# A change to a kernel

A Trainium2 kernel in raw Bass. Each change is traced through the code before it is run; then its result is given, and at the end why.

## The inputs

From the reference program:

~~~python
D_MODEL = 1024
BATCH = 1
SEQ = 256
DEPTH = 2
N_META = 16
N_A_LAYERS = DEPTH // 2
N_B_LAYERS = DEPTH - N_A_LAYERS
N_HEADS = 8
HEAD_DIM = D_MODEL // N_HEADS
N_KV_HEADS = 2
GROUP = N_HEADS // N_KV_HEADS
ROPE_THETA = 500000.0
IDX_HEADS = 4
IDX_DIM = 64
INDEX_TOPK = 256
Q_BLOCK = 128
PEER_HEADS = 8
PEER_QUERY_DIM = 256
PEER_HALF = PEER_QUERY_DIM // 2
N_KEYS = 128
N_EXPERTS = N_KEYS * N_KEYS
PEER_TOPK = 16
PEER_CHUNK = 128
RMS_EPS = 1e-6
A_Q = N_HEADS * HEAD_DIM
A_K = N_KV_HEADS * HEAD_DIM
A_V = N_KV_HEADS * HEAD_DIM
A_QI = IDX_HEADS * IDX_DIM
A_KI = IDX_DIM
A_WI = IDX_HEADS
A_COLS = A_Q + A_K + A_V + A_QI + A_KI + A_WI
A_SPLITS = [A_Q, A_Q + A_K, A_Q + A_K + A_V, A_Q + A_K + A_V + A_QI, A_Q + A_K + A_V + A_QI + A_KI]
kernel_name = "yoco_dsa_stickbreak_peer_meta"
_drawn_inputs = setup_inputs
def setup_inputs(seed: int = 0) -> dict:
    key = jax.random.key(seed)
    ks = jax.random.split(key, 20)
    f32 = jnp.float32
    hd = N_HEADS * HEAD_DIM
    def nrm(k, shape, scale):
        return jax.random.normal(k, shape, f32) * scale
    def gain(k, shape):
        return 1.0 + 0.02 * jax.random.normal(k, shape, f32)
    return {
        "x": nrm(ks[0], (BATCH, SEQ, D_MODEL), 1.0),
        "meta_tokens": nrm(ks[1], (N_META, D_MODEL), 1.0),
        "a_norm": gain(ks[2], (N_A_LAYERS, D_MODEL)),
        "a_w_in": nrm(ks[3], (N_A_LAYERS, D_MODEL, A_COLS), D_MODEL ** -0.5),
        "a_q_norm": gain(ks[4], (N_A_LAYERS, HEAD_DIM)),
        "a_k_norm": gain(ks[5], (N_A_LAYERS, HEAD_DIM)),
        "a_w_o": nrm(ks[6], (N_A_LAYERS, hd, D_MODEL), hd ** -0.5),
        "kv_norm": gain(ks[7], (D_MODEL,)),
        "kv_w": nrm(ks[8], (D_MODEL, 2 * N_KV_HEADS * HEAD_DIM), D_MODEL ** -0.5),
        "b_norm": gain(ks[9], (N_B_LAYERS, D_MODEL)),
        "b_w_q": nrm(ks[10], (N_B_LAYERS, D_MODEL, hd), D_MODEL ** -0.5),
        "b_w_o": nrm(ks[11], (N_B_LAYERS, hd, D_MODEL), hd ** -0.5),
        "ffn_norm": gain(ks[12], (DEPTH, D_MODEL)),
        "peer_w_q": nrm(ks[13], (DEPTH, D_MODEL, PEER_HEADS * PEER_QUERY_DIM), D_MODEL ** -0.5),
        "peer_subkeys": nrm(ks[14], (DEPTH, 2, N_KEYS, PEER_HALF), PEER_HALF ** -0.5),
        "peer_u": nrm(ks[15], (DEPTH, N_EXPERTS, D_MODEL), D_MODEL ** -0.5),
        "peer_v": nrm(ks[16], (DEPTH, N_EXPERTS, D_MODEL), 0.1),
    }
def setup_inputs(seed=0):
    import zlib
    import numpy as np
    out = dict(_drawn_inputs(seed))
    spreads = {}
    factors = {'a_q_norm': 8.0, 'a_k_norm': 8.0, 'kv_norm': 4.544, 'b_norm': 8.0, 'ffn_norm': 5.525}
    for name, (base, spread) in spreads.items():
        noise = np.random.default_rng([zlib.crc32(name.encode()), seed]).standard_normal(out[name].shape)
        drawn = base * np.exp(spread * noise) if base else spread * noise
        out[name] = __import__('jax').numpy.asarray(drawn.astype(out[name].dtype))
    for name, factor in factors.items():
        out[name] = (out[name] * factor).astype(out[name].dtype)
    return out
~~~

## The kernel

This version passes the check below. Parts that the changes do not touch are left out, as marked.

~~~python
from contextlib import ExitStack
import concourse.bass as bass
from concourse import mybir
F32 = mybir.dt.float32
U32 = mybir.dt.uint32
ALU = mybir.AluOpType
ACT = mybir.ActivationFunctionType
AX = mybir.AxisListType
P = 128
D = 1024
KC = D // P
META = 16
# ... lines 13 to 17 left out
HEADS = 8
# ... lines 19 to 40 left out
XC = META + P
class Chain:
    def __init__(self, eng, sem):
        self.eng, self.sem, self.n = eng, sem, 0
# ... lines 45 to 52 left out
def build(nc, x, meta, a_norm, a_w_in, a_q_norm, a_k_norm, a_w_o, kv_norm, kv_w, b_norm, b_w_q, b_w_o,
# ... lines 54 to 56 left out
    with ExitStack() as ctx:
        def sb(name, cols, dt=F32, rows=P):
            return ctx.enter_context(nc.sbuf_tensor(name, [rows, cols], dt))
        def sem(name):
            return ctx.enter_context(nc.semaphore(name))
        bank = ctx.enter_context(nc.psum_tensor("banks", [P, 8, 512], F32))
# ... lines 63 to 68 left out
        hx = hx_t[:, :].rearrange("p (i d) -> p i d", d=D)
        x1_t = sb("x_norm_T", KC * XC)
        xT = x1_t[:, :].rearrange("p (c n) -> p c n", n=XC)
        x2_t = sb("kv_norm_T", KC * XC)
        xT2 = x2_t[:, :].rearrange("p (c n) -> p c n", n=XC)
        qt_t = sb("queries_T", 2 * 4 * XC)
        QT = qt_t[:, :].rearrange("p (s m n) -> p s m n", s=2, n=XC)
        qm_t = sb("meta_queries_T", 2 * P)
        QM = qm_t[:, :].rearrange("p (c m) -> p c m", c=2)
        s_t = sb("scores", 9 * 2 * P)
        S0 = s_t[:, :].rearrange("p (h k) -> p h k", k=2 * P)
        xr_t = sb("x_rows", TILES * D)
        XR = xr_t[:, :].rearrange("p (i d) -> p i d", d=D)
# ... lines 82 to 88 left out
        SC, WK = e_t[:, 0:T], e_t[:, T:2 * T]
        R4 = r_t.rearrange("p (h k) -> p h k", k=T)
        C4 = R4
        q_t = [sb("q_T0", HEADS * META), sb("q_T1", HEADS * P), sb("q_T2", HEADS * P)]
        qT = [a[:, :].rearrange("p (h n) -> p h n", h=HEADS) for a in q_t]
# ... lines 94 to 97 left out
        oT = [a[:, :].rearrange("p (h n) -> p h n", h=HEADS) for a in o_t]
        oT = [oT[0], oT[1], oT[1]]
# ... lines 100 to 104 left out
        XH = sb("x_norm", D)
# ... lines 106 to 131 left out
        XSEL = sb("tokens_of_rows", META)
# ... lines 133 to 161 left out
        U_LATE = [wb_t[:, D * k:D * k + D] for k in range(WB)]
        V_LATE = [hx[:, 0, :], XR[:, 0, :], q_t[1][:, :], q_t[2][:, :], x2_t[:, 0:D], grow[:, :], XH[:, :], o_t[1][:, :]]
        s_x = [sem(f"s_x{i}") for i in range(TILES)]
        s_small = sem("s_small")
# ... lines 166 to 172 stand in the diff
        s_h0s = sem("s_h0s")
        s_h0S = sem("s_h0S")
        s_ev = sem("s_ev")
# ... lines 176 to 188 left out
        s_xh = sem("s_xh")
        s_xhT = sem("s_xhT")
        s_xT = sem("s_xT")
        s_proj = sem("s_proj")
# ... lines 193 to 198 left out
        s_qk = sem("s_qk")
# ... lines 200 to 213 left out
        s_pv = sem("s_pv")
        s_oT = sem("s_oT")
        s_wo = sem("s_wo")
        s_res = sem("s_res")
# ... lines 218 to 223 left out
        s_s = sem("s_s")
        s_S = sem("s_S")
# ... lines 226 to 228 left out
        s_dots = sem("s_dots")
# ... lines 230 to 237 left out
        NORM = {("a", 1): 0, ("a", 0): 1, ("a", 2): 2, ("f0", 1): 3, ("f0", 0): 4, ("f0", 2): 5,
                ("b", 0): 6, ("b", 1): 7, ("f1", 1): 8, ("b", 2): 9, ("f1", 2): 10}
        XTC = [2, 4, 6, 8, 10, 12, 14, 18, 20, 24, 26]
        GAIN = {"a": 0, "kv": 1, "b": 2, "f0": 3, "f1": 4}
        PARTS = {p: n + 1 for n, p in enumerate(((1, "x"), (0, "x"), (0, "k"), (1, "k"), (1, "qa"), (1, "qb"),
                                                 (2, "x"), (2, "k"), (2, "q"), (0, "q")))}
        EVICTED = {p: n + 1 for n, p in enumerate(((1, "x"), (0, "x"), (1, "qa"), (1, "qb"), (2, "x"), (2, "q"), (0, "q")))}
        COPIED = {0: 1, 1: 2, 2: 3}
        NORMED = {p: n + 1 for n, p in enumerate(((0, "k"), (1, "k"), (1, "qa"), (1, "qb"), (2, "k"), (2, "q"), (0, "q")))}
        INDEXED = {1: 1, 0: 2, 2: 3}
        TURNED = {p: n + 1 for n, p in enumerate(("x", "k", (1, "qa"), (1, "qb"), (2, "x"), (2, "k"), (2, "q"), (0, "q")))}
        WITH_Q = {(1, "qa"): 1, (1, "qb"): 2, (2, "q"): 3, (0, "q"): 4}
# ... lines 250 to 263 stand in the diff
        for _l, _i, _n in ((0, 1, 4), (0, 2, 4), (0, 0, 1), (1, 1, 4), (1, 2, 4)):
# ... lines 265 to 276 stand in the diff
                _place, _sem, _n, _ = BLOCKS[KEPT_FROM[_b]]
                BLOCKS.append((_place, _sem, _n, None))
                continue
            _until = {v: k for k, v in KEPT_FROM.items()}.get(_b, _b)
            if _b in KEPT_IN:
                _place, _sem = KEPT_IN[_b]
                _before = None
            else:
                _before, _k = slots.pop(slots.index(min(slots)))
                slots.append((_until, _k))
                _place, _sem = wb_t[:, D * _k:D * _k + D], s_wb[_k]
# ... lines 288 to 293 stand in the diff
        def turn_bank(l, i, g, j):
            return 2 - 2 * g + j if (l, i) == (0, 1) else (0, 4, 5)[j]
        def pv_bank(l, i, g):
# ... lines 297 to 309 left out
        def first_block(l, i, kind):
            at = {"wo": 0, "pq": 8} if l == 0 else {"kv": 0, "bq": 4, "wo": 12, "pq": 20}
            return STEPS[l, i] + at[kind]
        GROUPS = ([(0, 1, j) for j in range(8)] + [(0, 0, 0)] + [(0, 2, j) for j in range(8)] +
# ... lines 314 to 317 left out
        for _m in range(1, NG):
# ... lines 319 to 321 left out
        def place_of(r, slot0, first, late, landed):
# ... lines 323 to 325 left out
            turn, j = divmod(r - first, RING + len(late))
# ... lines 327 to 329 left out
            return ring[:, slot, :], s_ld[slot], 16 * (first // RING + turn + 1)
        def row_before(r, first, late):
            return r - RING if r < first else r - RING - len(late) if r >= first + len(late) else -1
        def u_place(r):
            return place_of(r, 0, U_FROM, U_LATE, s_lu)
# ... lines 335 to 341 stand in the diff
        X_ROWS = {(0, 1): 1, (0, 0): 2, (0, 2): 3, (1, 1): 4, (1, 2): 5}
        def half_work(l, i, g, slots):
            return [(k, name, l, i, g) for k, name in zip(slots, ("logits", "soft_a", "soft_b", "turn", "turned", "pv"))] + \
                ([(slots[2] + 1, "soft_c", l, i, g), (slots[2] + 2, "soft_d", l, i, g)] if l else [])
        def norm_work(k, kind, i):
            return [(k, "norm", kind, i), (k + 1, "xhT", kind, i), (k + 2, "xT", kind, i)]
        def blocks_work(name, what, blocks, slots):
            return [(k, name, *what, m) for m, k in zip(blocks, slots, strict=True)]
        def attention_a():
            wo, pq = ("wo", (0, 2)), ("pq", (0, 2))
            return ([(2, "pj", 2, "q"), (9, "pj", 0, "q")] +
                    [(k, "pick", 2, range(r, r + 1)) for k, r in zip((9, 10, 11, 12), range(4, 8))] +
# ... lines 354 to 381 stand in the diff
                work.setdefault(GROUPS[first + slot // 16], []).append((slot % 16, *what))
        def gaps(steps, n, slot):
            for k, name, *what in work.get(GROUPS[n], ()):
# ... lines 385 to 388 left out
        def _(sp):
            sp.dma_start(hx[:, 1, :], x[0, 0:P, :]).then_inc(s_x[1], 16)
            w_rows = a_w_in[0].rearrange("(c p) n -> p c n", p=P)
            def w_in(k, part):
                a, z = PCOLS[part]
                for hf in range(2):
                    c = slice(4 * hf, 4 * hf + 4)
                    w = w_q[:, c, a:z] if a < Q_COLS else w_r[:, c, a - Q_COLS:z - Q_COLS]
                    sp.dma_start(w, w_rows[:, c, a:z]).then_inc(s_win[2 * k + hf], 16)
            for n, g in enumerate((a_norm[0], kv_norm, b_norm[0], ffn_norm[0], ffn_norm[1])):
                sp.dma_start(g_rows[8 * n:8 * n + 8, :], g.rearrange("(c p) -> c p", p=P)).then_inc(s_small, 16)
            w_in(0, "x")
            sp.dma_start(sk_rows, peer_subkeys.rearrange("l c k d -> k (l c) d")).then_inc(s_sk, 16)
            sp.dma_start(hx[:META, 0, :], meta).then_inc(s_x[0], 16)
            for k, part in enumerate(("x", "k", "qa", "qb")):
                if k:
                    w_in(k, part)
                if part == "x":
                    sp.dma_start(RO[:META, 0, :], rope[0:META, :]).then_inc(s_rope, 16)
                    sp.dma_start(RO[:, 1:3, :], rope[META:T, :].rearrange("(i p) c -> p i c", p=P)).then_inc(s_rope, 16)
                    sp.dma_start(qg[:, :], a_q_norm.broadcast_to([P, P])).then_inc(s_rope, 16)
                    sp.dma_start(kg[:, :], a_k_norm.broadcast_to([P, P])).then_inc(s_rope, 16)
                if part == "k":
                    sp.dma_start(hx[:, 2, :], x[0, P:2 * P, :]).then_inc(s_x[2], 16)
            sp.dma_start(grow[:, :], ffn_norm[0:1].broadcast_to([P, D])).then_inc(s_grow, 16)
# ... lines 414 to 439 stand in the diff
            for i in (1, 2):
                sp.wait_ge(s_fin, FIN[1, i])
                sp.dma_start(out[0, (i - 1) * P:i * P, :], hx[:, i, :]).then_inc(s_out, 16)
            sp.wait_ge(s_out, 32)
        @block.gpsimd
        def _(pool):
# ... lines 446 to 461 left out
            pool.affine_select(out=BIAS0[:META, :], in_=BIAS0[:META, :], compare_op=ALU.is_ge,
                               fill=NEG, base=0, pattern=[[-1, META]], channel_multiplier=1).then_inc(s_const, 1)
# ... lines 464 to 466 left out
            pool.sem_inc(s_const, 1)
# ... lines 468 to 471 left out
            def u_rows_of(n, k):
                if k == 0:
                    pool.wait_ge(s_ids, n + 1)
                    if n == 0:
                        pool.wait_ge(s_proj, PARTS[2, "k"])
                r = 16 * n + k
                if r == U_FROM:
                    pool.wait_ge(s_wbu, len(STREAM))
                if row_before(r, U_FROM, U_LATE) >= 0:
                    pool.wait_ge(s_dots, row_before(r, U_FROM, U_LATE) + 1)
                gather(u_rows, IDS[n % 4], k, *u_place(r)[:2])
            def v_rows_of(n, k):
                if n == 0 and k < RING:
                    if k < RING - 1:
                        pool.wait_ge(s_wqu, k + 1)
                    else:
# ... lines 488 to 494 stand in the diff
                    pool.wait_ge(s_vused, row_before(r, V_FROM, V_LATE) + 1)
                gather(v_rows, IDS[n % 4], k, *v_place(r)[:2])
            for s in range(16 * NG + LAG):
# ... lines 498 to 502 left out
        def _(act):
            c = Chain(act, s_actc)
            A = act.activation
            def norm(kind, i):
# ... lines 507 to 515 left out
                else:
                    act.wait_ge(s_res, WO_CHUNK[0 if kind == "f0" else 1, i or 2] + 2)
                A(XH[:n, :], hx[:n, i, :], ACT.Square, accum_out=SSQ[:n, k:k + 1]).then_inc(s_ssq, 1)
# ... lines 519 to 521 left out
                A(XH[:n, :], hx[:n, i, :], ACT.Copy, scale=RS[:n, k:k + 1]).then_inc(s_xh, 1)
            def project(i, part):
                n, b, pj = NT[i], PBANK[i, part], PJ[i, part]
                act.wait_ge(s_proj, PARTS[i, part])
                if part == "q":
                    src, own = bank[:n, b:b + 2, :].rearrange("p b (h d) -> p (b h) d", d=P), hs if i else hs0
# ... lines 528 to 530 left out
                elif part == "k":
                    A(pj[:n, 8:10, :], bank[:n, b, 0:256].rearrange("p (h d) -> p h d", d=P), ACT.Copy)
                    A(V[:n, i, :], bank[:n, b, 256:512], ACT.Copy).then_inc(s_pjd, 1)
# ... lines 534 to 545 left out
            def qk(i, part):
                n, h0, h1 = NT[i], *HEAD_RANGE[part]
                act.wait_ge(s_hms, NORMED[i, part])
                own = hs0 if (i, part) == (0, "q") else hs
                A(own[:n, 20 + h0:20 + h1], own[:n, h0:h1], ACT.Sqrt).then_inc(s_hroot, 1)
            def qk_out(i, part):
                n, (h0, h1) = NT[i], HEAD_RANGE[part]
                act.wait_ge(s_qkT, TURNED[i, part])
                if part in ("qa", "qb"):
                    src = bank[:, 4 if part == "qa" else 5, :].rearrange("p (h n) -> p h n", n=n)
                else:
                    src = bank[:, 0:2, :].rearrange("p b (h n) -> p (b h) n", n=n) if n == P else \
                        bank[:, 0, :8 * n].rearrange("p (h n) -> p h n", n=n)
                A(qT[i][:, h0:h1, :], src, ACT.Copy).then_inc(s_qk, 1)
            def select(i):
                n, keys = NT[i], KEYS[i]
                act.wait_ge(s_idx, i)
                if i == 1:
                    src = bank[:n, 0:2, :].rearrange("p b (t k) -> p t b k", k=256)[:, :, :, :keys]
                    A(R4[:n, :, :keys].rearrange("p (t b) k -> p t b k", b=2), src, ACT.Relu, scale=IDX_SCALE).then_inc(s_relu, 1)
# ... lines 566 to 582 left out
            def turned(l, i, g):
                n, u = NT[i], 2 * ATT[l, i] + g
                act.wait_ge(s_PTp, u + 1)
                A(weights_at(l, i, g)[:n, i, :GROUP * n], bank[:n, turn_bank(l, i, g, i), :GROUP * n], ACT.Copy).then_inc(s_PT, 1)
                if (l, i, g) == (0, 1, 0):
                    A(weights_at(l, i, g)[:META, 0, :GROUP * n], bank[:META, turn_bank(l, i, g, 0), :GROUP * n], ACT.Copy).then_inc(s_PTd, 1)
            def pv(l, i, g):
                n, u = NT[i], 2 * ATT[l, i] + g
                act.wait_ge(s_pv, u + 1)
# ... lines 592 to 612 stand in the diff
                if i == 0:
                    A(S0[:, 8, :], bank[:, 0, 0:2 * P], ACT.Copy).then_inc(s_S, 1)
                    return
                if (l, i) != (0, 1):
                    prev = {(0, 2): 0, (1, 1): 9, (1, 2): 17}[l, i]
                    act.wait_ge(s_ids, prev + 2 * q + 2)
                if (l, i) == (0, 1):
                    act.wait_ge(s_rstd, NORM["f0", 1] + 1)
                    h, root = 1 if q == 0 else 0, RS[:, NORM["f0", 1]:NORM["f0", 1] + 1]
                    A(S0[:, 2 * q + h:2 * q + 2, :], bank[:, q % 2, 2 * P * h:].rearrange("p (h k) -> p h k", k=2 * P), ACT.Copy,
                      scale=root).then_inc(s_S, 1)
                    return
                A(S0[:, 2 * q:2 * q + 2, :], bank[:, q % 2, :].rearrange("p (h k) -> p h k", h=2), ACT.Copy).then_inc(s_S, 1)
            def first_head():
                act.wait_ge(s_wbu, first_block(0, 1, "pq") + 2)
                A(QT[:, 0, 0:2, 0:P], bank[:, 2, 0:2 * P].rearrange("p (m n) -> p m n", n=P), ACT.Copy).then_inc(s_h0, 1)
                act.wait_ge(s_h0s, 1)
                act.wait_ge(s_rstd, NORM["f0", 1] + 1)
                A(S0[:, 0, :], bank[:, 1, 0:2 * P], ACT.Copy, scale=RS[:, NORM["f0", 1]:NORM["f0", 1] + 1]).then_inc(s_h0S, 1)
            def kv(i, m):
                if m < 3:
                    return
                e = EVENTS[1, i, "kv", 0]
                act.wait_ge(s_wbu, first_block(1, i, "kv") + 4)
                a, w = (0, META + P) if i == 1 else (META + P, P)
                A(kT[:, :, a:a + w], bank[:, 2:4, :w], ACT.Copy).then_inc(s_ev, 1)
                if i == 1:
# ... lines 640 to 650 stand in the diff
            A(GE[:, 0:1], ones[:, 0:1], ACT.Sqrt)
            norm("a", 1)
            norm("a", 0)
# ... lines 654 to 678 left out
            def gelu(n, half):
                a = slice(8 * half, 8 * half + 8)
                act.wait_ge(s_dots, 16 * n + 8 * half + 8)
# ... lines 682 to 684 left out
            def x_to_banks(w):
                first, _, (l, i), scores_before = X_BANKS[w]
                act.wait_ge(s_xr, X_ROWS[l, i])
                if scores_before:
                    act.wait_ge(s_S, SCORES[scores_before] + 1)
# ... lines 690 to 692 left out
            def diagonals(n, half):
                act.wait_ge(s_act, 2 * n + half + 1)
                w, own = (P, ident) if GROUPS[n][1] else (META, XSEL)
# ... lines 696 to 727 left out
        def _(dve):
            c = Chain(dve, s_dve)
            tt, ts, stt = dve.tensor_tensor, dve.tensor_scalar, dve.scalar_tensor_tensor
# ... lines 731 to 745 left out
            def xt(kind, i):
# ... lines 747 to 754 left out
                for hf in range(2):
                    dve.wait_ge(s_xhT, 2 * k + hf + 1)
                    src = bank[:, 4 + hf, :4 * n].rearrange("p (c n) -> p c n", n=n)
# ... lines 758 to 794 left out
            def qk(i, part, half=0):
# ... lines 796 to 803 left out
                own = hs0 if (i, part) == (0, "q") else hs
# ... lines 805 to 844 left out
            def select(i, rounds=range(TOPK // 8)):
# ... lines 846 to 852 left out
                for r in rounds:
                    src, dst = (SC, WK) if r % 2 == 0 else (WK, SC)
# ... lines 855 to 867 left out
            def soft_a(l, i, g):
# ... lines 869 to 872 left out
                if l == 0:
                    bias = BIAS[:n, :keys] if i else BIAS0[:n, :]
                    stt(z, logit_banks(l, i, g), SCALE, bias.unsqueeze(1).broadcast_to([n, GROUP, keys]),
                        ALU.mult, ALU.add).then_inc(s_zread, 1)
                    dve.wait_ge(s_zread, u + 1)
                    c.do(dve.reduce_max(red[:n, r:r + 4], z, AX.X))
                    tt(z, z, red[:n, r:r + 4].unsqueeze(2).broadcast_to([n, GROUP, keys]), ALU.subtract).then_inc(s_e1, 1)
# ... lines 880 to 883 left out
            def soft_b(l, i, g):
# ... lines 885 to 888 left out
                if l == 0:
                    c.do(dve.reduce_sum(red[:n, r + 4:r + 8], z, AX.X))
                    c.do(dve.reciprocal(red[:n, r + 8:r + 12], red[:n, r + 4:r + 8]))
                    tt(z, z, red[:n, r + 8:r + 12].unsqueeze(2).broadcast_to([n, GROUP, keys]), ALU.mult).then_inc(s_prob, 1)
# ... lines 893 to 897 left out
            def soft_c(l, i, g):
                n, keys = NT[i], KEYS[i]
                c.need()
                for h in range(GROUP):
                    ins = dve.tensor_tensor_scan(C4[:n, h, 0:keys][:, ::-1], ones[:n, :].broadcast_to([n, keys]),
                                                 E4[:n, h, 0:keys][:, ::-1], 0.0, ALU.mult, ALU.add)
                c.mark(ins)
            def soft_d(l, i, g):
                n, keys = NT[i], KEYS[i]
                z, cs = logits_at(l, i, g)[:n, :, :keys], C4[:n, :, :keys]
                mask = later(i, 1).unsqueeze(1).broadcast_to([n, GROUP, keys])
                c.need()
# ... lines 910 to 920 stand in the diff
                   "xrow": xrow}
            for i in (1, 0):
                norm("a", i)
# ... lines 924 to 1058 left out
        def _(pe):
            mm = pe.matmul
# ... lines 1061 to 1065 left out
            def xht(kind, i):
                k, n = NORM[kind, i], NT[i]
                src = XH[:n, :]
                if (kind, i) == ("f0", 1):
                    src = hx[:n, i, :]
                else:
                    pe.wait_ge(s_xh, k + 1)
                for hf in range(2):
# ... lines 1074 to 1077 left out
                    for m in range(4):
                        cc = 4 * hf + m
                        ins = put(bank[:, 4 + hf, m * n:m * n + n], src[:, P * cc:P * cc + P])
                    ins.then_inc(s_xhT, 1)
            def project(i, part, chunks=range(KC)):
                n, b = NT[i], PBANK[i, part]
                src, o = (xT, META) if i == 1 else (xT2, META if i else 0)
# ... lines 1085 to 1099 left out
                for cc in chunks:
                    if cc % 4 == 0 and (i, part) in ((1, "x"), (0, "k"), (1, "qa"), (1, "qb")):
                        pe.wait_ge(s_win[2 * ("x", "k", "qa", "qb").index(part) + cc // 4], 16)
                    cols = [(0, 512), (512, 1024)] if part == "q" else [(1792, 1856)] if (i, part) == (0, "x") else [PCOLS[part]]
# ... lines 1104 to 1132 left out
            def qk_t(i, part):
                n, pj, (h0, h1) = NT[i], PJ[i, part], HEAD_RANGE[part]
                pe.wait_ge(s_roped, NORMED[i, part])
                if (i, part) == (2, "q"):
                    pe.wait_ge(s_S, 2)
                    pe.wait_ge(s_qkd, KEPT[2, "k"])
                elif part == "q":
                    pe.wait_ge(s_qk, WITH_Q[2, "q"])
                else:
                    pe.wait_ge(s_xT, XTC[NORM["a", 2]])
# ... lines 1143 to 1147 left out
            def select(i):
# ... lines 1149 to 1152 left out
                for h in range(IDX_HEADS):
                    r = slice(64 * (h % 2), 64 * (h % 2) + 64)
                    dst = bank[:n, h % 2, 256 * (h // 2):256 * (h // 2) + keys] if i == 1 else bank[:n, (0, 1, 2, 6)[h], :keys]
                    ins = mm(dst, qiT[i][r, h // 2, :], kiT[r, :keys], start=True, stop=True)
                ins.then_inc(s_idx, 1)
            def logits(l, i, g):
                n, keys = NT[i], KEYS[i]
                if (l, i) == (0, 1):
                    pe.wait_ge(s_qk, WITH_Q[1, "qb" if g else "qa"])
                    if g == 0:
                        pe.wait_ge(s_pjd, COPIED[1])
                        pe.wait_ge(s_qkd, KEPT["k"])
                    else:
                        pe.wait_ge(s_pj, EVICTED[1, "qb"])
# ... lines 1167 to 1173 stand in the diff
                    ins = mm(logit_banks(l, i, g)[:, h, :], qT[i][:, GROUP * g + h, :], kT[:, g, :keys], start=True, stop=True)
                ins.then_inc(s_logit, 1)
            def turn(l, i, g):
                n, u = NT[i], 2 * ATT[l, i] + g
# ... lines 1178 to 1186 left out
            def pv(l, i, g):
# ... lines 1188 to 1191 left out
                for j in range(i + 1):
                    kn = NT[j]
                    ins = mm(bank[:, pv_bank(l, i, g), :GROUP * n], V[:kn, j, P * g:P * g + P], weights_at(l, i, g)[:kn, j, :GROUP * n],
                             start=j == 0, stop=j == i)
                ins.then_inc(s_pv, 1)
                if (l, i) != (0, 1):
                    pe.wait_ge(s_oT, u + 1)
            def weights(b, n=512):
                place, landed, value, _ = BLOCKS[b]
                pe.wait_ge(landed, value)
                return place.rearrange("p (c n) -> p c n", n=n)
            def two_banks(e):
                if e >= 2:
                    pe.wait_ge(s_ev, e - 1)
# ... lines 1206 to 1236 stand in the diff
                        for q in range(2):
                            ins = mm(bank[:, to + m // 2, P * q:P * q + P], ws[:, k, P * q:P * q + P], xT[:, cc, o:o + w],
# ... lines 1239 to 1250 stand in the diff
                if se:
# ... lines 1252 to 1258 stand in the diff
                ins.then_inc(s_s, 1)
            def first_scores():
                pe.wait_ge(s_h0, 1)
                for k in range(2):
                    ins = mm(bank[:, 1, P * k:P * k + P], QT[:, 0, k, 0:P], skT[:, k, :], start=True, stop=True)
                ins.then_inc(s_h0s, 1)
            def xrow0():
                pe.wait_ge(s_xh, NORM["f0", 0] + 1)
# ... lines 1267 to 1269 left out
            def kv(i, m):
                b, e = first_block(1, i, "kv") + m, EVENTS[1, i, "kv", 0]
                if m == 0:
                    pe.wait_ge(s_xT, XTC[NORM["b", i]])
# ... lines 1274 to 1276 left out
                ws = weights(b)
                for k in range(2):
                    cc = 2 * m + k
                    first, last = cc == 0, cc == KC - 1
                    for g in range(KV):
                        mm(bank[:, 2 + g, :w], ws[:, k, P * g:P * g + P], xT2[:, cc, o:o + w], start=first, stop=last)
                    ins = mm(bank[:, 4, 0:256], xT2[:, cc, META:META + P], ws[:, k, 256:512], start=first, stop=last)
                    if i == 1:
# ... lines 1285 to 1298 stand in the diff
            pe.wait_ge(s_setup, 1)
            xht("a", 1)
            project(1, "x")
# ... lines 1302 to 1349 left out
            def v_sum(n, k):
# ... lines 1351 to 1360 left out
                first = k == 0 and (n == 0 or n - 1 in ENDS)
# ... lines 1362 to 1373 left out
def _rope_table():
    import numpy as np
    pos = np.arange(T, dtype=np.float32)
    cols = []
# ... lines 1378 to 1381 left out
    return np.ascontiguousarray(np.concatenate(cols, axis=1).astype(np.float32))
def kernel(**inputs):
# ... lines 1384 to 1389 left out
    for name in _INS + ["rope"]:
        a = _rope_table() if name == "rope" else _np.ascontiguousarray(inputs[name])
        arrays[f"in_{name}_dram"] = a
        args.append(nc.dram_tensor(f"in_{name}_dram", a.shape, _mybir.dt.from_np(a.dtype), kind="ExternalInput").ap())
    args.append(nc.dram_tensor("out_0_dram", (1, 2 * P, D), F32, kind="ExternalOutput").ap())
# ... lines 1395 to 1397 left out
~~~

## The check

Each version is built for the chip and then run in the instruction-level simulator with its race detector on. The run must end, and the outputs must be finite and agree with the reference within bounds. A version can fail by a data race, a semaphore race, a deadlock, NaN or inf, wrong values, a read of memory that it has not written, or a refusal by the build. The simulator fills memory that was never written with NaN and refuses most reads of bytes that still belong to an earlier tile.

## Change 1, to the kernel above

~~~diff
--- before.py
+++ after.py
@@ -166,7 +166,6 @@
         s_rope = sem("s_rope")
         s_win = [sem(f"s_win{c}") for c in range(8)]
         s_wb = [sem(f"s_wb{k}") for k in range(WB)]
-        s_kept = {(l, k): sem(f"s_kept{l}{k}") for l in range(2) for k in range(2 + l)}
         s_wbu = sem("s_wbu")
         s_wqu = sem("s_wqu")
         s_h0 = sem("s_h0")
@@ -250,14 +249,13 @@
         KEPT = {"x": 1, "k": 2, (2, "x"): 3, (2, "k"): 4}
         ATT = {(0, 1): 0, (0, 0): 1, (0, 2): 2, (1, 1): 3, (1, 2): 4}
         STEPS = {(0, 1): 0, (0, 2): 24, (1, 1): 48, (1, 2): 84}
-        WO_FIRST = (0, 1, 4, 5, 2, 3, 6, 7)
-        STREAM = [("a_wo", m) for m in WO_FIRST] + [("pq0", m) for m in range(16)] + \
+        STREAM = [("a_wo", m) for m in range(8)] + [("pq0", m) for m in range(16)] + \
                  [("a_wo", m) for m in range(8)] + [("pq0", m) for m in range(16)] + \
                  ([("kv", m) for m in range(4)] + [("b_wq", m) for m in range(8)] +
                   [("b_wo", m) for m in range(8)] + [("pq1", m) for m in range(16)]) * 2
         EVENTS = {}
         for _l, _i in ((0, 1), (0, 2), (1, 1), (1, 2)):
-            for _k, _m in ((("pq", 4),) if _l == 0 else (("kv", 2), ("bq", 2), ("pq", 4))):
+            for _k, _m in ((("pq", 3 if _i == 1 else 2),) if _l == 0 else (("kv", 2), ("bq", 1), ("pq", 2))):
                 for _q in range(_m):
                     EVENTS[_l, _i, _k, _q] = len(EVENTS)
         SCORES = {}
@@ -265,12 +263,6 @@
             for _q in range(_n):
                 SCORES[_l, _i, _q] = len(SCORES)
         KEPT_IN, KEPT_FROM = {}, {}
-        for _l, _kept in ((0, (q_t[1][:, :], x2_t[:, 0:D])), (1, (hx[:, 0, :], XR[:, 0, :], q_t[1][:, :]))):
-            _first, _second = STEPS[_l, 1] + (8 if _l == 0 else 20), STEPS[_l, 2] + (8 if _l == 0 else 20)
-            for _k in range(4):
-                KEPT_FROM[_second + 12 + _k] = _first + 12 + _k
-                if _k < len(_kept):
-                    KEPT_IN[_first + 12 + _k] = _kept[_k], s_kept[_l, _k]
         BLOCKS, loads, slots = [], {}, [(-1, k) for k in range(WB)]
         for _b in range(len(STREAM)):
             if _b in KEPT_FROM:
@@ -288,6 +280,14 @@
             loads[_sem.name] = loads.get(_sem.name, 0) + 1
             BLOCKS.append((_place, _sem, 16 * loads[_sem.name], _before))
         WO_CHUNK = {(0, 1): 0, (0, 2): 2, (1, 1): 4, (1, 2): 6}
+        def quarters(l, i):
+            return [(4 * q, 4, q, q + 1) for q in range(2)] + [(8, 8, 2, 4)] if (l, i) == (0, 1) else [(0, 8, 0, 2), (8, 8, 2, 4)]
+        def pq_part(l, i, m):
+            for e, (first, count, q0, q1) in enumerate(quarters(l, i)):
+                if first <= m < first + count:
+                    return EVENTS[l, i, "pq", e], m - first, count, q0, q1
+        def pq_event(l, i, q):
+            return [EVENTS[l, i, "pq", e] for e, (_, _, q0, q1) in enumerate(quarters(l, i)) if q0 <= q < q1][0]
         PBANK = {(1, "x"): 3, (0, "x"): 7, (0, "k"): 6, (1, "k"): 2, (1, "qa"): 0, (1, "qb"): 1, (2, "x"): 7, (2, "k"): 7,
                  (2, "q"): 6, (0, "q"): 6}
         PCOLS = {"x": (1536, A_COLS), "k": (1024, 1536), "qa": (0, 512), "qb": (512, 1024)}
@@ -335,7 +335,7 @@
         def v_place(r):
             return place_of(r, RING, V_FROM, V_LATE, s_lv)
         ENDS = {7: (0, 1), 8: (0, 0), 16: (0, 2), 24: (1, 1), 32: (1, 2)}
-        X_BANKS = ((110, 127, (0, 1), (0, 0, 0)), (131, 143, (0, 0), None), (147, 189, (0, 2), None),
+        X_BANKS = ((111, 127, (0, 1), (0, 0, 0)), (131, 143, (0, 0), None), (147, 189, (0, 2), None),
                    (263, 271, (0, 2), (1, 1, 3)), (275, 317, (1, 1), None),
                    (391, 399, (1, 1), (1, 2, 3)), (403, 527, (1, 2), None))
         XP = bank[:, 0:2, :].rearrange("p b n -> p (b n)")
@@ -354,28 +354,26 @@
                     blocks_work("pq", (0, 1), range(4, 8), (10, 11, 12, 13)) + [(14, "scores", 0, 1, 1)] +
                     [(15, "qk_a", 2, "q"), (15, "qk", 2, "q"), (17, "qk_b", 2, "q"), (18, "qkT", 2, "q"), (18, "qk_out", 2, "q"),
                      (17, "qk_a", 0, "q"), (17, "qk", 0, "q"), (19, "qk_b", 0, "q"), (20, "qkT", 0, "q"), (20, "qk_out", 0, "q")] +
-                    blocks_work("pq", (0, 1), range(8, 12), (15, 17, 19, 21)) + [(23, "scores", 0, 1, 2)] +
+                    blocks_work("pq", (0, 1), range(8, 12), (15, 17, 19, 21)) +
                     half_work(0, 0, 0, (24, 24, 24, 25, 25, 26)) + half_work(0, 0, 1, (27, 27, 27, 28, 28, 29)) +
-                    blocks_work("pq", (0, 1), range(12, 16), (24, 26, 28, 29)) + [(30, "scores", 0, 1, 3)] +
+                    blocks_work("pq", (0, 1), range(12, 16), (24, 26, 28, 29)) + [(30, "scores", 0, 1, 2), (31, "scores", 0, 1, 3)] +
                     half_work(0, 2, 0, (31, 31, 33, 35, 37, 38)) + half_work(0, 2, 1, (40, 40, 42, 44, 46, 47)) +
-                    blocks_work(*wo, range(0, 4), (48, 51, 53, 56)) + [(58, "res", 0, 2, 0)] +
-                    blocks_work(*wo, range(4, 8), (59, 61, 64, 67)) + [(69, "res", 0, 2, 1)] +
+                    blocks_work(*wo, range(8), (48, 51, 53, 56, 59, 61, 64, 67)) + [(68, "res", 0, 2, 0), (69, "res", 0, 2, 1)] +
                     norm_work(70, "f0", 0) + [(71, "xrow0"), (72, "xrow", 0, 0)] +
                     norm_work(72, "f0", 2) + [(74, "xrow", 0, 2)] +
                     blocks_work(*pq, range(16), (75, 77, 79, 81, 83, 84, 86, 88, 90, 92, 94, 96, 98, 100, 102, 104)) +
-                    [(84, "scores", 0, 2, 0), (91, "scores", 0, 2, 1), (98, "scores", 0, 2, 2), (106, "scores", 0, 2, 3),
-                     (106, "scores", 0, 0, 0)])
+                    [(91, "scores", 0, 2, 0), (92, "scores", 0, 2, 1), (106, "scores", 0, 2, 2), (107, "scores", 0, 2, 3),
+                     (108, "scores", 0, 0, 0)])
         def attention_b(i):
             wo, pq = ("wo", (1, i)), ("pq", (1, i))
             return ((norm_work(18, "b", 0) if i == 1 else []) + norm_work(20 if i == 1 else 19, "b", i) +
                     blocks_work("kv", (i,), range(0, 4), (24, 26, 28, 30)) +
                     blocks_work("bq", (i,), range(0, 8), (32, 33, 35, 37, 39, 41, 43, 45)) +
                     half_work(1, i, 0, (47, 47, 51, 55, 57, 58)) + half_work(1, i, 1, (60, 60, 64, 68, 70, 71)) +
-                    blocks_work(*wo, range(0, 4), (72, 74, 76, 78)) + [(80, "res", 1, i, 0)] +
-                    blocks_work(*wo, range(4, 8), (80, 82, 84, 86)) + [(88, "res", 1, i, 1)] +
+                    blocks_work(*wo, range(8), (72, 74, 76, 78, 80, 82, 84, 86)) + [(87, "res", 1, i, 0), (88, "res", 1, i, 1)] +
                     norm_work(89, "f1", i) + [(91, "xrow", 1, i)] +
                     blocks_work(*pq, range(16), (92, 94, 95, 97, 98, 100, 101, 103, 104, 106, 107, 109, 110, 112, 113, 115)) +
-                    [(99, "scores", 1, i, 0), (105, "scores", 1, i, 1), (111, "scores", 1, i, 2), (117, "scores", 1, i, 3)])
+                    [(104, "scores", 1, i, 0), (105, "scores", 1, i, 1), (116, "scores", 1, i, 2), (117, "scores", 1, i, 3)])
         work = {}
         for first, steps in ((0, attention_a()), (9, attention_b(1)), (17, attention_b(2))):
             for slot, *what in steps:
@@ -414,26 +412,18 @@
             rows = {"a_wo": a_w_o[0], "b_wo": b_w_o[0], "pq0": peer_w_q[0], "pq1": peer_w_q[1], "kv": kv_w,
                     "b_wq": b_w_q[0]}
             rows = {k: w.rearrange("(c p) n -> p c n", p=P) for k, w in rows.items()}
-            def kept_place_free(b):
-                if b < STEPS[1, 1]:
-                    sp.wait_ge(s_pv, 2)
-                    sp.wait_ge(s_proj, PARTS[0, "q"])
-                else:
-                    sp.wait_ge(s_pv, 2 * ATT[1, 1] + 2)
-                    sp.wait_ge(s_xh, NORM["b", 0] + 1)
-                    sp.wait_ge(s_dots, 16 * 9)
             for b, (kind, m) in enumerate(STREAM):
                 if b in KEPT_FROM:
                     continue
                 place, landed, _, before = BLOCKS[b]
-                if b in KEPT_IN:
-                    kept_place_free(b)
-                elif before >= 0:
+                if before >= 0:
                     sp.wait_ge(s_wbu, before + 1)
                 if b == STEPS[1, 1]:
                     sp.wait_ge(s_xr, 3)
                     sp.dma_start(grow[:, :], ffn_norm[1:2].broadcast_to([P, D])).then_inc(s_grow, 16)
-                at, cols, n = 2 * (m % 4), 512 * (m // 4), 512
+                at, cols, n = m % 8, D * (m // 8), D
+                if kind == "kv" or STEPS[0, 1] + 12 <= b < STEPS[0, 1] + 16:
+                    at, cols, n = 2 * (m % 4), 512 * (m // 4), 512
                 if STEPS[0, 1] + 8 <= b < STEPS[0, 1] + 12:
                     at, cols, n = 4 * (m % 2), 256 * (m // 2), 256
                 sp.dma_start(place.rearrange("p (c n) -> p c n", n=n), rows[kind][:, at:at + D // n, cols:cols + n]).then_inc(landed, 16)
@@ -488,7 +478,6 @@
                         pool.wait_ge(s_proj, PARTS[0, "q"])
                 r = 16 * n + k
                 if r == V_FROM:
-                    pool.wait_ge(s_wbu, len(STREAM))
                     pool.wait_ge(s_xr, X_ROWS[1, 2])
                     pool.wait_ge(s_xhT, 2 * len(NORM))
                 if row_before(r, V_FROM, V_LATE) >= 0:
@@ -592,21 +581,32 @@
                 A(oT[i][:, GROUP * g:GROUP * (g + 1), :],
                   bank[:, pv_bank(l, i, g), :GROUP * n].rearrange("p (h n) -> p h n", n=n), ACT.Copy).then_inc(s_oT, 1)
             def pq(l, i, m):
-                if m % 4 < 3:
+                e, at, count, q0, q1 = pq_part(l, i, m)
+                if at < count - 1:
                     return
-                q, e, se = m // 4, EVENTS[l, i, "pq", m // 4], SCORES[l, i, m // 4]
-                w = XC if (l, i) == (0, 2) else P
-                b = 2 + 2 * (e % 2)
+                se = SCORES[l, i, q0]
                 act.wait_ge(s_wbu, first_block(l, i, "pq") + m + 1)
                 if se:
-                    act.wait_ge(s_s, se - 1)
-                if (l, i, q) == (0, 1, 0):
+                    act.wait_ge(s_s, se if count == 8 else se - 1)
+                b = 2 + 2 * (e % 2)
+                if (l, i, q0) == (0, 1, 0):
                     A(QT[:, 0, 2:4, 0:P], bank[:, b + 1, 0:2 * P].rearrange("p (m n) -> p m n", n=P), ACT.Copy).then_inc(s_ev, 1)
-                    return
-                src = bank[:, b:b + 2, 0:2 * w].rearrange("p b (m n) -> p b m n", n=w)
-                if w == XC:
-                    A(QM[:, :, :].rearrange("p c (h t) -> p h c t", t=META)[:, 2 * q:2 * q + 2], src[:, :, :, 0:META], ACT.Copy)
-                A(QT[:, q % 2, :, 0:w].rearrange("p (b m) n -> p b m n", b=2), src, ACT.Copy).then_inc(s_ev, 1)
+                elif (l, i) == (0, 2):
+                    own = QT[:, :, :, 0:XC].rearrange("p s m n -> p (s m) n")
+                    meta = QM[:, :, :].rearrange("p c (h t) -> p h c t", t=META)
+                    for j in range(3):
+                        c0, c1 = 3 * j, min(3 * j + 3, 8)
+                        src = bank[:, 2 + j, 0:XC * (c1 - c0)].rearrange("p (m n) -> p m n", n=XC)
+                        for c in range(c0, c1):
+                            A(meta[:, 2 * q0 + c // 2, c % 2, :], src[:, c - c0, 0:META], ACT.Copy)
+                        ins = A(own[:, c0:c1, :], src, ACT.Copy)
+                    ins.then_inc(s_ev, 1)
+                elif count == 8:
+                    A(QT[:, :, :, 0:P].rearrange("p s m n -> p (s m) n"), bank[:, b:b + 2, :].rearrange("p b (m n) -> p (b m) n", n=P),
+                      ACT.Copy).then_inc(s_ev, 1)
+                else:
+                    A(QT[:, q0 % 2, :, 0:P].rearrange("p (b m) n -> p b m n", b=2),
+                      bank[:, b:b + 2, 0:2 * P].rearrange("p b (m n) -> p b m n", n=P), ACT.Copy).then_inc(s_ev, 1)
             def scores(l, i, q):
                 se = SCORES[l, i, q]
                 act.wait_ge(s_s, se + 1)
@@ -640,11 +640,12 @@
                     A(V[:META, 0, :], bank[:META, 5, 0:256], ACT.Copy)
                 A(V[:, i, :], bank[:, 4, 0:256], ACT.Copy).then_inc(s_ev, 1)
             def bq(i, m):
-                if m % 4 < 3:
+                if m < KC - 1:
                     return
-                e = EVENTS[1, i, "bq", m // 4]
+                e = EVENTS[1, i, "bq", 0]
                 act.wait_ge(s_wbu, first_block(1, i, "bq") + m + 1)
-                A(qT[i][:, m - 3:m + 1, :], bank[:, 2 + 2 * (e % 2), :].rearrange("p (h n) -> p h n", n=P), ACT.Copy).then_inc(s_ev, 1)
+                b = 2 + 2 * (e % 2)
+                A(qT[i][:, :, :], bank[:, b:b + 2, :].rearrange("p b (h n) -> p (b h) n", n=P), ACT.Copy).then_inc(s_ev, 1)
             gap = {"norm": norm, "qk": qk, "qk_out": qk_out, "soft_a": soft, "soft_d": soft_d, "turned": turned,
                    "pv": pv, "pq": pq, "scores": scores, "kv": kv, "bq": bq, "pj": project}
             act.wait_ge(s_ones, 1)
@@ -910,11 +911,13 @@
                 c.do(tt(z, z, cs, ALU.subtract))
                 tt(z, z, mask, ALU.min).then_inc(s_e3, 1)
             def res(l, i, m):
-                q = WO_CHUNK[l, i] + m
-                dve.wait_ge(s_wo, q + 1)
+                if m == 0:
+                    dve.wait_ge(s_wo, WO_CHUNK[l, i] // 2 + 1)
+                else:
+                    dve.wait_ge(s_wbu, first_block(l, i, "wo") + HEADS)
                 d = slice(512 * m, 512 * m + 512)
                 if (l, i) == (0, 2):
-                    tt(hx[:META, 0, d], hx[:META, 0, d], bank[:META, 4, :], ALU.add)
+                    tt(hx[:META, 0, d], hx[:META, 0, d], bank[:META, 4 - 2 * m, :], ALU.add)
                 tt(hx[:, i, d], hx[:, i, d], bank[:, 3 + 2 * m, :], ALU.add).then_inc(s_res, 1)
             gap = {"norm": norm, "xT": xt, "qk_a": qk_a, "qk_b": qk_b, "pick": select, "soft_a": soft_a, "soft_b": soft_b, "soft_c": soft_c, "soft_d": soft_d,
                    "turned": turned, "res": res,
@@ -1167,7 +1170,7 @@
                 elif l == 0 and g == 0:
                     pe.wait_ge(s_S, 4 if i else 3)
                 if l == 1 and g == 0:
-                    pe.wait_ge(s_ev, EVENTS[1, i, "bq", 1] + 1)
+                    pe.wait_ge(s_ev, EVENTS[1, i, "bq", 0] + 1)
                     pe.wait_ge(s_S, SCORES[(0, 0, 0) if i == 1 else (1, 1, 3)] + 1)
                     pe.wait_ge(s_dots, X_BANKS[2 if i == 1 else 4][1] + 1)
                 for h in range(GROUP):
@@ -1206,31 +1209,31 @@
                 return 2 + 2 * (e % 2)
             def wo(l, i, m):
                 b = first_block(l, i, "wo") + m
-                if (l, i) == (0, 1):
-                    if m % 4 == 0:
-                        pe.wait_ge(s_oT, m // 4 + 1)
-                    m = WO_FIRST[m]
-                hf = m // 4
-                if (l, i) == (0, 2) and m == 4:
-                    pe.wait_ge(s_res, WO_CHUNK[l, i] + 1)
-                w = weights(b)
-                for k in range(2):
-                    h = 2 * (m % 4) + k
-                    ins = mm(bank[:, 3 + 2 * hf, :], oT[i][:, h, :], w[:, k, :], start=h == 0, stop=h == HEADS - 1)
+                if (l, i) == (0, 1) and m % 4 == 0:
+                    pe.wait_ge(s_oT, m // 4 + 1)
+                w = weights(b, D)
+                for hf in range(2):
+                    d = slice(512 * hf, 512 * hf + 512)
+                    ins = mm(bank[:, 3 + 2 * hf, :], oT[i][:, m, :], w[:, 0, d], start=m == 0, stop=m == HEADS - 1)
                     if (l, i) == (0, 2):
-                        ins = mm(bank[:META, 4, :], oT[0][:, h, :], w[:, k, :], start=h == 0, stop=h == HEADS - 1)
+                        ins = mm(bank[:META, 4 - 2 * hf, :], oT[0][:, m, :], w[:, 0, d], start=m == 0, stop=m == HEADS - 1)
+                    if m == HEADS - 1 and hf == 0:
+                        ins.then_inc(s_wo, 1)
                 ins.then_inc(s_wbu, 1)
-                if m % 4 == 3:
-                    pe.wait_ge(s_wbu, b + 1)
-                    pe.sem_inc(s_wo, 1)
             def pq(l, i, m):
                 o, w = (0, META + P) if (l, i) == (0, 2) else (META, P)
-                b, e = first_block(l, i, "pq") + m, EVENTS[l, i, "pq", m // 4]
+                b, (e, at, count, q0, q1) = first_block(l, i, "pq") + m, pq_part(l, i, m)
                 if m == 0:
                     pe.wait_ge(s_xT, XTC[NORM[("f0", "f1")[l], i]])
                     pe.wait_ge(s_relu, 2)
-                to = two_banks(e) if m % 4 == 0 else 2 + 2 * (e % 2)
-                ws = weights(b, 256 if (l, i) == (0, 1) and m < 4 else 512)
+                if (l, i) == (0, 2):
+                    to, by = 2, 3
+                    if at == 0:
+                        pe.wait_ge(s_ev, e)
+                else:
+                    to, by = two_banks(e) if at == 0 else 2 + 2 * (e % 2), count // 2
+                n = D if count == 8 else 256 if m < 4 else 512
+                ws = weights(b, n)
                 if (l, i) == (0, 1) and m < 4:
                     for k in range(4):
                         cc = 4 * (m % 2) + k
@@ -1239,12 +1242,12 @@
                                      start=cc == 0 and q == 0, stop=cc == KC - 1, skip_group_check=True)
                     ins.then_inc(s_wbu, 1)
                     return
-                for k in range(2):
-                    cc = 2 * (m % 4) + k
-                    for q in range(4):
-                        a = w * (q % 2)
-                        ins = mm(bank[:, to + q // 2, a:a + w], ws[:, k, P * q:P * q + P], xT[:, cc, o:o + w],
-                                 start=cc == 0 and q % 2 == 0, stop=cc == KC - 1, skip_group_check=True)
+                for k in range(D // n):
+                    cc = D // n * at + k
+                    for q in range(n // P):
+                        a = w * (q % by)
+                        ins = mm(bank[:, to + q // by, a:a + w], ws[:, k, P * q:P * q + P], xT[:, cc, o:o + w],
+                                 start=cc == 0 and q % by == 0, stop=cc == KC - 1, skip_group_check=True)
                 ins.then_inc(s_wbu, 1)
             def scores(l, i, q):
                 se = SCORES[l, i, q]
@@ -1252,7 +1255,7 @@
                     pe.wait_ge(s_S, se)
                 if se == 2:
                     pe.wait_ge(s_qk, WITH_Q[0, "q"])
-                pe.wait_ge(s_ev, EVENTS[l, i or 2, "pq", q if i else 3] + 1)
+                pe.wait_ge(s_ev, pq_event(l, i or 2, q if i else 3) + 1)
                 for k in range(2 if se == 0 else 0, 4 if i else 2):
                     qs = QM[:, k, :] if i == 0 else QT[:, q % 2, k, :][:, META:XC] if (l, i) == (0, 2) else QT[:, q % 2, k, 0:P]
                     ins = mm(bank[:, q % 2, P * k:P * k + P], qs, skT[:, 2 * l + k % 2, :], start=True, stop=True)
@@ -1285,14 +1288,13 @@
                         ins = mm(bank[:META, 5, 0:256], xT2[:, cc, 0:META], ws[:, k, 256:512], start=first, stop=last)
                 ins.then_inc(s_wbu, 1)
             def bq(i, m):
-                b, e = first_block(1, i, "bq") + m, EVENTS[1, i, "bq", m // 4]
-                to = two_banks(e) if m % 4 == 0 else 2 + 2 * (e % 2)
-                ws = weights(b)
-                for k in range(2):
-                    cc = 2 * (m % 4) + k
-                    for h in range(4):
-                        ins = mm(bank[:, to, P * h:P * h + P], ws[:, k, P * h:P * h + P], xT[:, cc, META:META + P],
-                                 start=cc == 0 and h == 0, stop=cc == KC - 1, skip_group_check=True)
+                b, e = first_block(1, i, "bq") + m, EVENTS[1, i, "bq", 0]
+                to = two_banks(e) if m == 0 else 2 + 2 * (e % 2)
+                ws = weights(b, D)
+                for h in range(HEADS):
+                    a = P * (h % 4)
+                    ins = mm(bank[:, to + h // 4, a:a + P], ws[:, 0, P * h:P * h + P], xT[:, m, META:META + P],
+                             start=m == 0 and h % 4 == 0, stop=m == KC - 1, skip_group_check=True)
                 ins.then_inc(s_wbu, 1)
             gap = {"xhT": xht, "qkT": qk_t, "logits": logits, "turn": turn, "pv": pv, "wo": wo,
                    "pq": pq, "scores": scores, "xrow0": xrow0, "kv": kv, "bq": bq}
~~~

### Trace

1. The diff, hunk by hunk.
- `s_kept` is dropped.
- `WO_FIRST` is dropped from `STREAM`. `EVENTS` shrinks to pq 3 for (0,1), pq 2 elsewhere, and bq 1.
- `KEPT_IN` and `KEPT_FROM` are left empty.
- `quarters`, `pq_part` and `pq_event` are added.
- `X_BANKS` starts at 111 instead of 110.
- The slots of scores, wo and res move.
- SP drops `kept_place_free`, and most blocks become one 128-row chunk by 1024 columns.
- Pool drops the wait on `s_wbu` at `V_FROM`.
- ACT `pq` evicts halves (for the first two events of (0,1) still quarters) into QT and QM, and `bq` evicts all eight heads into qT.
- DVE `res` waits on `s_wo` or `s_wbu`, and its META bank becomes `4 - 2 * m`.
- PE `logits` waits on bq event 0.
- PE `wo`, `pq`, `scores` and `bq` take the new layout in banks 2 to 5.

2. Block layout. For b = 16..23 of (0,1), m = 8..15, SP loads `at = m % 8`, columns 1024..2047. PE reads it with `count == 8`, `n = D` and `cc = at`, and q of 0..7 lands in bank `to + q // 4` at 128*(q%4). Blocks 12..15 are loaded with 512 columns and read with n = 512, cc = 2*at+k. Blocks 8..11 keep 256. kv keeps 512, matching `weights(b)`. Sizes agree throughout.

3. Kept places. With `KEPT_FROM` empty, each block takes a `wb_t` slot, and `before` holds the prior user. Does dropping the `s_wbu` wait at `V_FROM` expose a place? `V_LATE` names q_t[1], x2_t, hx[:,0], XR[:,0] and others. The late pq1 blocks no longer live there. `s_xhT` at 2*11 comes from PE after kv, logits and wo of (1,2), and `s_xr` covers `grow`. The suspicion closes.

4. wo and res. At m = 7 the first half's last matmul (for (0,2) the META one into bank 4) increments `s_wo`. The second half writes banks 5 and 2 while DVE reads 3 and 4. Targets are 0//2+1 = 1, then 2, 3, 4. The second res waits on `s_wbu` at first_block + 8, which is the same m = 7 instruction that writes the second half. The banks are distinct, so no `start` clears another group. Closed.

5. QT reuse. SCORES are (0,1): 0..3, (0,2): 4..7, (0,0): 8, (1,1): 9..12, (1,2): 13..16. The third event of (0,1) has q0 = 2, se = 2, and waits `s_s` at 2, so scores 0 and 1 are done before QT is overwritten. For (0,2) the second event waits `s_s` at 6. QT halves are safe.

6. (0,2) packing. Three banks hold 3, 3 and 2 columns of 144: 432 of 512 words. `pe.wait_ge(s_ev, e)` with e = 3 or 4 means every earlier event is evicted. `ins` of j = 2 carries the increment, and strict FIFO on ScalarE, which the Trainium skill's PSUM page states, keeps the earlier copies ahead of it. Closed.

7. Events and banks in layer 1. Now kv(1,1) is 5 (kT from banks 2 and 3) and 6 (V from banks 4 and 5); bq is 7. `two_banks(7)` waits `s_ev` at 6 and returns bank 4. Value 6 covers events 0..5 only, so the ACT reads of bank 4 and `bank[:META, 5, 0:256]` (event 6) are not covered. In the old numbering kv was 8 and 9, and bq 10 took banks 2 and 3 after `s_ev` 9, which matched. Here bq m = 0 at slot 32 may write bank 4 while ACT still reads it. Other PE waits between slots 30 and 32 stand in lines left out, so this is a possible race. For (1,2) bq is 12, banks 2 and 3, wait 11: covered.

8. Slots against the waits of `logits`. The new list of attention_a puts `scores` of (0,1,2) at slot 30, where it was 23; its event now needs pq m = 15 at slot 29. Does anything between 23 and 30 depend on it? `half_work(0, 0, 0, (24, ...))` puts `logits` (0,0,0) at slot 24. PE code there: `elif l == 0 and g == 0: pe.wait_ge(s_S, 4 if i else 3)`. With i = 0 the target is 3.

9. Count `s_S` by hand. `scores` on ACT adds one for each call: (0,1,0) gives 1, and (0,1,1) at slot 14 gives 2. `first_head` adds to `s_h0S`, not to `s_S`. The later waits `SCORES[...] + 1` agree with one increment per scores call. Value 3 is given only by the eviction in `scores(0,1,2)`. That ACT copy first waits `s_s` at se + 1 = 3, which needs the PE matmuls of `scores(0,1,2)`.

10. Can those matmuls be issued before the wait? `work` is filed under `GROUPS[first + slot // 16]` at `slot % 16`: slot 24 is group 1, step 8; slot 30 is group 1, step 14. Both are PE work, and the sequencer reads one stream; the skill allows reordering only of LDWEIGHTS ahead of matmuls. PE therefore stands at step 8 with `s_S` at 2, waiting for a value that its own step 14 would produce. pq m = 12..15 at slots 24, 26, 28 and 29 also stay behind it. In the old list scores at 23 came before logits at 24, and the wait was met.

11. The rest. `logits` (0,2) at slot 31 waits 4; `scores(0,1,3)` at 31 precedes it in the list, so that pair alone would be in order. In layer 1, bq event 0 stands for the whole query, and logits wait on it plus 1, which matches.

12. Weighing. The bank 4 race of step 7 lies in the groups after 9, which PE does not reach. The stall of steps 8 to 10 lies in group 1, depends on no timing, and no other increment is printed that would release it. The forecast is that PE hangs at `logits(0,0,0)` and the other engines then wait on PE.

Verdict before the run: it deadlocks (chance of passing: 3 in 100).

### Result

The version deadlocked.

~~~text
DeadlockException: Deadlock detected!
simulate(): machine quiescent with 49 timeline(s) still parked — deadlock:
  core 0 I-10573: parked on SemWait { wait: SyncWait { sync_type: semaphore, id: 201, ant_name: Some("s_S"), wait_mode: sem_ge_imm, wait_value: Some(3), wait_reg: None }, receive_overhead_ns: 29 }
  core 0 I-121: parked on SemWait { wait: SyncWait { sync_type: semaphore, id: 119, ant_name: Some("s_wbu"), wait_mode: sem_ge_imm, wait_value: Some(21), wait_reg: None }, receive_overhead_ns: 0 }
  core 0 I-4773: parked on SemWait { wait: SyncWait { sync_type: semaphore, id: 155, ant_name: Some("s_e1"), wait_mode: sem_ge_imm, wait_value: Some(3), wait_reg: None }, receive_overhead_ns: 8 }
[cut]
~~~

## Trying a fix

Steps 8 to 10 found it: I-10573 is PE's wait for `s_S` 3; `s_wbu` 21 and `s_e1` 3 likely belong to SP and ACT. A repair must finish `pq` and `scores(0,1,2)` before slot 24, keeping the wait's protection. Step 7's bank 4 needs `s_ev` 7.

~~~diff
--- before.py
+++ after.py
@@ -355,7 +355,7 @@
                     [(15, "qk_a", 2, "q"), (15, "qk", 2, "q"), (17, "qk_b", 2, "q"), (18, "qkT", 2, "q"), (18, "qk_out", 2, "q"),
                      (17, "qk_a", 0, "q"), (17, "qk", 0, "q"), (19, "qk_b", 0, "q"), (20, "qkT", 0, "q"), (20, "qk_out", 0, "q")] +
-                    blocks_work("pq", (0, 1), range(8, 12), (15, 17, 19, 21)) +
+                    blocks_work("pq", (0, 1), range(8, 16), (15, 16, 17, 18, 19, 20, 21, 22)) + [(23, "scores", 0, 1, 2)] +
                     half_work(0, 0, 0, (24, 24, 24, 25, 25, 26)) + half_work(0, 0, 1, (27, 27, 27, 28, 28, 29)) +
-                    blocks_work("pq", (0, 1), range(12, 16), (24, 26, 28, 29)) + [(30, "scores", 0, 1, 2), (31, "scores", 0, 1, 3)] +
+                    [(31, "scores", 0, 1, 3)] +
                     half_work(0, 2, 0, (31, 31, 33, 35, 37, 38)) + half_work(0, 2, 1, (40, 40, 42, 44, 46, 47)) +
                     blocks_work(*wo, range(8), (48, 51, 53, 56, 59, 61, 64, 67)) + [(68, "res", 0, 2, 0), (69, "res", 0, 2, 1)] +
@@ -1290,4 +1290,6 @@
             def bq(i, m):
                 b, e = first_block(1, i, "bq") + m, EVENTS[1, i, "bq", 0]
+                if m == 0:
+                    pe.wait_ge(s_ev, e)
                 to = two_banks(e) if m == 0 else 2 + 2 * (e % 2)
                 ws = weights(b, D)
~~~

All eight blocks now precede `scores(0,1,2)` at slot 23, so `s_S` reaches 3 before `logits(0,0,0)`, and banks 2 and 3 are evicted before that attention starts. `bq` waits for both `kv` evictions, issued earlier on ACT, so no cycle follows. The risk is a later fault in left-out lines, or block loads held back by something in slots 16 to 22; the order of blocks is unchanged. Chance of passing: 77 in 100.

The patched version passed the check.

The run confirms that the patched version ends with accepted outputs; it was not run on a chip. Finishing `pq` and `scores(0,1,2)` by slot 23 cures the stall. It is not the only repair, as "must" above has it: placing the halves of (0,0) behind `scores(0,1,2)` would break the same cycle, but that was not tried. It gives up the placing of four `pq` blocks among the two halves of (0,0). The added `bq` wait was not tested alone. For (1,2) it also covers event 11, a read of bank 4, which that `bq` does not write.

## Why change 1 failed

A wait can be met only by work that neither stands behind it in the same queue nor needs work that does. Before the change `scores(0,1,2)` in slot 23 stood ahead of `logits(0,0,0)` in slot 24. The change put it in slot 30, behind that `logits`, whose wait for `s_S` at 3 needs it. A wait nobody meets would hang a chip too (not run).

The trace in hindsight. The forecast was right, by the true cause. Steps 8 to 10 decided it, and the printed wait for `s_S` at 3 shows that the count stayed below 3.

Step 1 has two false phrases. It says that the slots of `wo` move, while the diff keeps them at 48 to 67 and at 72 to 86 and only merges each pair of lists into one. It also has "`scores` and `bq` take the new layout in banks 2 to 5". `scores` writes `bank[:, q % 2, ...]`, banks 0 and 1; the change alters its `s_ev` wait.

Step 7 rests in part on left-out lines, and the failing run stopped too early to test it. Its event numbers recount, but one phrase is false: the old `bq` 10 took bank 2 alone, since it wrote `bank[:, to, P * h:P * h + P]`, not banks 2 and 3. The patched version makes `bq` wait for `s_ev` at 7, which covers the read of event 6, but its pass does not show whether a race was there without that wait.

To carry over. When a change moves a producer to a later slot of a single engine's queue, or makes it need work in a later slot, recount every wait on that engine between the old and new slots whose target needs that producer, directly or through another engine. When events are renumbered, also recheck any bank choice taken from their parity.
